# First mixer step unrolled on the tensor, scalar and vector engines; a new reuse gate for the experts' output buffer

A Trainium2 kernel in raw Bass, reviewed for correctness before it was run.

## The reference

~~~python
import jax, jax.numpy as jnp
from jax import lax
import numpy as np
D_MODEL = 1024
BATCH = 1
SEQ = 2048
DEPTH = 1
DEC_BATCH = 1
DEC_SEQ = 32
PAST_LEN = 256
CHUNK = 64
D_CONV = D_MODEL // 2
D_LRU = D_MODEL - D_CONV
N_LRU_HEADS = 8
LRU_HEAD_DIM = D_LRU // N_LRU_HEADS
CONV_A_WIDTH = 3
CONV_B_WIDTH = 4
LRU_C = 8.0
N_GROUPS = 4
EXPERTS_PER_GROUP = 4
N_EXPERTS = N_GROUPS * EXPERTS_PER_GROUP
TOP_K_INNER = 2
D_EXPERT = D_MODEL // 4
D_IN_PROJ = 3 * D_CONV + 2 * D_LRU
ALPHA = (2.0 * DEPTH) ** 0.25
BETA = (8.0 * DEPTH) ** -0.25
LN_EPS = 1e-5
kernel_name = "hybrid_conv_rglru_hiermoe_stream_step"
def layer_norm(x, g, b):
    xf = x.astype(jnp.float32)
    mu = jnp.mean(xf, axis=-1, keepdims=True)
    var = jnp.mean(jnp.square(xf - mu), axis=-1, keepdims=True)
    return ((xf - mu) * lax.rsqrt(var + LN_EPS) * g.astype(jnp.float32)
            + b.astype(jnp.float32)).astype(x.dtype)
def causal_depthwise_conv(u, prev, w):
    width = w.shape[0]
    T = u.shape[1]
    up = jnp.concatenate([prev.astype(u.dtype), u], axis=1)
    y = up[:, 0:T] * w[0]
    for k in range(1, width):
        y = y + up[:, k:k + T] * w[k]
    return y, up[:, up.shape[1] - (width - 1):]
def rg_lru(xc, h_prev, wa, ba, wx, bx, lam):
    bsz, T, _ = xc.shape
    xh = xc.reshape(bsz, T, N_LRU_HEADS, LRU_HEAD_DIM)
    r = jax.nn.sigmoid(jnp.einsum('bthi,hij->bthj', xh, wa).reshape(bsz, T, D_LRU) + ba)
    i = jax.nn.sigmoid(jnp.einsum('bthi,hij->bthj', xh, wx).reshape(bsz, T, D_LRU) + bx)
    log_a = -LRU_C * r.astype(jnp.float32) * jax.nn.softplus(-lam.astype(jnp.float32))
    a = jnp.exp(log_a)
    b = jnp.sqrt(-jnp.expm1(2.0 * log_a)) * (i * xc).astype(jnp.float32)
    b = b.at[:, 0].add(a[:, 0] * h_prev.astype(jnp.float32))
    def combine(left, right):
        a1, b1 = left
        a2, b2 = right
        return a1 * a2, a2 * b1 + b2
    _, h = lax.associative_scan(combine, (a, b), axis=1)
    return h.astype(xc.dtype), h[:, -1].astype(h_prev.dtype)
def hybrid_mixer(x, conv_a_prev, conv_b_prev, h_prev, w_in, conv_a_w, conv_b_w,
                 conv_b_bias, lru_wa, lru_ba, lru_wx, lru_bx, lru_lambda, w_out):
    proj = x @ w_in
    gate_b, gate_c, val_a, val_b, gate_lru = jnp.split(
        proj, [D_CONV, 2 * D_CONV, 3 * D_CONV, 3 * D_CONV + D_LRU], axis=-1)
    u = gate_c * val_a
    uc, new_conv_a = causal_depthwise_conv(u, conv_a_prev, conv_a_w)
    y_a = gate_b * uc
    xc, new_conv_b = causal_depthwise_conv(val_b, conv_b_prev, conv_b_w)
    xc = xc + conv_b_bias
    h, new_h = rg_lru(xc, h_prev, lru_wa, lru_ba, lru_wx, lru_bx, lru_lambda)
    y_b = h * jax.nn.gelu(gate_lru)
    out = jnp.concatenate([y_a, y_b], axis=-1) @ w_out
    return out, new_conv_a.astype(conv_a_prev.dtype), new_conv_b.astype(conv_b_prev.dtype), new_h
def hier_moe(x, w_router_group, w_router_expert, moe_w1, moe_w3, moe_w2):
    shp = x.shape
    xt = x.reshape(-1, D_MODEL)
    p_grp = jax.nn.softmax((xt @ w_router_group).astype(jnp.float32), axis=-1)
    g_idx = jnp.argmax(p_grp, axis=-1)
    g_gate = jnp.take_along_axis(p_grp, g_idx[:, None], axis=-1)
    e_logits = (xt @ w_router_expert).astype(jnp.float32).reshape(-1, N_GROUPS, EXPERTS_PER_GROUP)
    e_logits = jnp.take_along_axis(e_logits, g_idx[:, None, None], axis=1)[:, 0]
    top_v, top_i = lax.top_k(e_logits, TOP_K_INNER)
    top_w = jax.nn.softmax(top_v, axis=-1) * g_gate
    expert_id = g_idx[:, None] * EXPERTS_PER_GROUP + top_i
    gates = jnp.sum(jax.nn.one_hot(expert_id, N_EXPERTS, dtype=jnp.float32)
                    * top_w[..., None], axis=1)
    h = jax.nn.silu(jnp.einsum('nd,edf->nef', xt, moe_w1)) * jnp.einsum('nd,edf->nef', xt, moe_w3)
    h = h * gates.astype(h.dtype)[..., None]
    y = jnp.einsum('nef,efd->nd', h, moe_w2)
    return y.reshape(shp)
def trunk_layer(x, conv_a_prev, conv_b_prev, h_prev, ln1_g, ln1_b, w_in, conv_a_w,
                conv_b_w, conv_b_bias, lru_wa, lru_ba, lru_wx, lru_bx, lru_lambda, w_out,
                ln2_g, ln2_b, w_router_group, w_router_expert, moe_w1, moe_w3, moe_w2):
    m, nca, ncb, nh = hybrid_mixer(x, conv_a_prev, conv_b_prev, h_prev, w_in, conv_a_w,
                                   conv_b_w, conv_b_bias, lru_wa, lru_ba, lru_wx, lru_bx,
                                   lru_lambda, w_out)
    x = layer_norm(ALPHA * x + m, ln1_g, ln1_b)
    x = layer_norm(ALPHA * x + hier_moe(x, w_router_group, w_router_expert, moe_w1, moe_w3, moe_w2),
                   ln2_g, ln2_b)
    return x, nca, ncb, nh
def setup_inputs(seed: int = 0) -> dict:
    key = jax.random.key(seed)
    ks = jax.random.split(key, 24)
    f32 = jnp.float32
    nrm = lambda k, shp, s: jax.random.normal(k, shp, f32) * s
    L = DEPTH
    u = jax.random.uniform(ks[13], (L, D_LRU), f32, 0.9, 0.999)
    a_base = u ** (1.0 / LRU_C)
    return {
        "x_prompt": nrm(ks[0], (BATCH, SEQ, D_MODEL), 1.0),
        "x_sample": nrm(ks[1], (DEC_BATCH, DEC_SEQ, D_MODEL), 1.0),
        "state_conv_a": nrm(ks[2], (L, DEC_BATCH, CONV_A_WIDTH - 1, D_CONV), 1.0),
        "state_conv_b": nrm(ks[3], (L, DEC_BATCH, CONV_B_WIDTH - 1, D_LRU), 1.0),
        "state_lru_h": nrm(ks[4], (L, DEC_BATCH, D_LRU), 0.5),
        "ln1_g": 1.0 + nrm(ks[5], (L, D_MODEL), 0.02),
        "ln1_b": nrm(ks[6], (L, D_MODEL), 0.02),
        "w_in": nrm(ks[7], (L, D_MODEL, D_IN_PROJ), D_MODEL ** -0.5),
        "conv_a_w": nrm(ks[8], (L, CONV_A_WIDTH, D_CONV), CONV_A_WIDTH ** -0.5),
        "conv_b_w": nrm(ks[9], (L, CONV_B_WIDTH, D_LRU), CONV_B_WIDTH ** -0.5),
        "conv_b_bias": nrm(ks[10], (L, D_LRU), 0.02),
        "lru_wa": nrm(ks[11], (L, N_LRU_HEADS, LRU_HEAD_DIM, LRU_HEAD_DIM), LRU_HEAD_DIM ** -0.5),
        "lru_ba": nrm(ks[12], (L, D_LRU), 0.1),
        "lru_wx": nrm(ks[14], (L, N_LRU_HEADS, LRU_HEAD_DIM, LRU_HEAD_DIM), LRU_HEAD_DIM ** -0.5),
        "lru_bx": nrm(ks[15], (L, D_LRU), 0.1),
        "lru_lambda": jnp.log(a_base) - jnp.log1p(-a_base),
        "w_out": nrm(ks[16], (L, D_MODEL, D_MODEL), BETA * D_MODEL ** -0.5),
        "ln2_g": 1.0 + nrm(ks[17], (L, D_MODEL), 0.02),
        "ln2_b": nrm(ks[18], (L, D_MODEL), 0.02),
        "w_router_group": nrm(ks[19], (L, D_MODEL, N_GROUPS), D_MODEL ** -0.5),
        "w_router_expert": nrm(ks[20], (L, D_MODEL, N_EXPERTS), D_MODEL ** -0.5),
        "moe_w1": nrm(ks[21], (L, N_EXPERTS, D_MODEL, D_EXPERT), D_MODEL ** -0.5),
        "moe_w3": nrm(ks[22], (L, N_EXPERTS, D_MODEL, D_EXPERT), D_MODEL ** -0.5),
        "moe_w2": nrm(ks[23], (L, N_EXPERTS, D_EXPERT, D_MODEL), BETA * D_EXPERT ** -0.5),
    }
def reference(x_prompt, x_sample, state_conv_a, state_conv_b, state_lru_h, ln1_g, ln1_b,
              w_in, conv_a_w, conv_b_w, conv_b_bias, lru_wa, lru_ba, lru_wx, lru_bx,
              lru_lambda, w_out, ln2_g, ln2_b, w_router_group, w_router_expert,
              moe_w1, moe_w3, moe_w2):
    bp = x_prompt.shape[0]
    yp, ys = x_prompt, x_sample
    ca_p, cb_p, h_p, ca_s, cb_s, h_s = [], [], [], [], [], []
    for l in range(DEPTH):
        w = (ln1_g[l], ln1_b[l], w_in[l], conv_a_w[l], conv_b_w[l], conv_b_bias[l],
             lru_wa[l], lru_ba[l], lru_wx[l], lru_bx[l], lru_lambda[l], w_out[l],
             ln2_g[l], ln2_b[l], w_router_group[l], w_router_expert[l],
             moe_w1[l], moe_w3[l], moe_w2[l])
        yp, a1, b1, h1 = trunk_layer(
            yp,
            jnp.zeros((bp, CONV_A_WIDTH - 1, D_CONV), state_conv_a.dtype),
            jnp.zeros((bp, CONV_B_WIDTH - 1, D_LRU), state_conv_b.dtype),
            jnp.zeros((bp, D_LRU), state_lru_h.dtype), *w)
        ys, a2, b2, h2 = trunk_layer(ys, state_conv_a[l], state_conv_b[l], state_lru_h[l], *w)
        ca_p.append(a1); cb_p.append(b1); h_p.append(h1)
        ca_s.append(a2); cb_s.append(b2); h_s.append(h2)
    return (yp, ys, jnp.stack(ca_p), jnp.stack(cb_p), jnp.stack(h_p),
            jnp.stack(ca_s), jnp.stack(cb_s), jnp.stack(h_s))
_drawn_inputs = setup_inputs
def setup_inputs(seed=0):
    import zlib
    import numpy as np
    out = dict(_drawn_inputs(seed))
    spreads = {}
    factors = {}
    for name, (base, spread) in spreads.items():
        noise = np.random.default_rng([zlib.crc32(name.encode()), seed]).standard_normal(out[name].shape)
        drawn = base * np.exp(spread * noise) if base else spread * noise
        out[name] = __import__('jax').numpy.asarray(drawn.astype(out[name].dtype))
    for name, factor in factors.items():
        out[name] = (out[name] * factor).astype(out[name].dtype)
    return out
~~~

## The kernel before

This version passed the check below.

Parts that the change does not touch are left out, as marked.

~~~python
from contextlib import ExitStack
import concourse.bass as bass
from concourse import mybir
F32 = mybir.dt.float32
F32R = mybir.dt.float32r
I32 = mybir.dt.int32
ALU = mybir.AluOpType
ACT = mybir.ActivationFunctionType
AX = mybir.AxisListType
P = 128
D = 1024
KT = D // P
SEQ, DEC = 2048, 32
TOK = SEQ + DEC
CHUNK = 416
NCH = TOK // CHUNK
HEAD = SEQ - (NCH - 1) * CHUNK
GAP = 3
EXT = HEAD + GAP + DEC
LRU_N = EXT + 1
GROUPS = 4
MT = 5
WP = MT + 1
XP = KT // 2
NT = -(-TOK // P)
TAIL = TOK - (NT - 1) * P
ROWS = NT * P
NG, NE_G, NE = 4, 4, 16
FE = 256
FT = FE // P
TOPK = 2
STEPS = (TOPK * TOK + NE * P) // P
NR = NG + NE
ALPHA = 2.0 ** 0.25
LN_EPS = 1e-5
GELU_A, GELU_B = 0.7978845608028654, 0.7978845608028654 * 0.044715
(CA0, CA1, CA2, CB0, CB1, CB2, CB3, CBIAS, RBIAS, IBIAS, LAM, HA0, HA1, HB0, HB1, HB2, HPREV, NCOL) = range(18)
SA_P, SB_P, SA_S, SB_S, SH_P, SH_S, NST = 0, 2, 5, 7, 10, 11, 12
C_ID, C_TRI, C_ONE, C_IO = 0, P, 2 * P, 3 * P
C_DEC = 4 * P
C_THR, C_TOK, C_VAL, C_INV = (C_DEC + NG + NT * i for i in range(4))
C_SEG = C_INV + NT
C_PAD = C_SEG + NT * NE
NCONST = C_PAD + 1
def mixer_phase(nc, x_t, w_in, w_lru, chan, y_scr, states):
    with ExitStack() as ctx:
        def sb(name, shape, dt=F32):
            return ctx.enter_context(nc.sbuf_tensor(name, shape, dt))
        def sem(name):
            return ctx.enter_context(nc.semaphore(name))
# ... lines 51 to 78 left out
        ps = [ctx.enter_context(nc.psum_tensor(f"ps_{n}", [P, 512], F32))
# ... lines 80 to 118 left out
        def _(pool):
            pool.dma_start(par[:], chan).then_inc(s_par, 16)
            for i in range(WP):
                if i >= 2:
                    pool.wait_ge(s_wlo, i - 1)
                dst = w_raw[:, i % 2] if i < MT else w_raw[:, i % 2, 0:2]
                src = w_in[i] if i < MT else w_lru[0]
                pool.dma_start(dst, src).then_inc(s_wraw[i % 2], 16)
            with pool.Fori(1, GROUPS) as j:
                for i in range(WP):
                    pool.wait_ge(s_wlo, j * WP + (i - 1))
                    if i < MT:
                        pool.dma_start(w_raw[:, i % 2],
                                       w_in[bass.ds(j * MT + i, 1)].rearrange("o p k n -> p (o k) n")).then_inc(s_wraw[i % 2], 16)
                    else:
                        pool.dma_start(w_raw[:, i % 2, 0:2],
                                       w_lru[bass.ds(j, 1)].rearrange("o p k n -> p (o k) n")).then_inc(s_wraw[i % 2], 16)
        @block.sync
        def _(sp):
            def load_x(c, first):
                for n in range(XP):
                    if not (first and n < 2):
                        sp.wait_ge(s_xlo, c * XP + (n - 1))
                    sp.dma_start(x_raw[:, n % 2], x_t[:, 2 * n:2 * n + 2, bass.ds(c * CHUNK, CHUNK)]).then_inc(s_xraw[n % 2], 16)
            def store_y(j, c, last):
                q = j * NCH + c
                for src, s_ready, s_out, half in ((ya, s_ya, s_ya_out, 0), (yb, s_yb, s_yb_out, GROUPS)):
                    sp.wait_ge(s_ready, q + 1)
                    row = y_scr[bass.ds(j + half, 1)].rearrange("o p t -> p (o t)")
                    if last:
                        sp.dma_start(row[:, SEQ - HEAD:SEQ], src[:, 0:HEAD]).then_inc(s_out, 16)
                        sp.dma_start(row[:, SEQ:TOK], src[:, HEAD + GAP:EXT]).then_inc(s_out, 16)
                    else:
                        sp.dma_start(row[:, bass.ds(c * CHUNK, CHUNK)], src[:, 0:CHUNK]).then_inc(s_out, 16)
            load_x(0, True)
            with sp.Fori(0, NCH - 1) as c:
                load_x(c + 1, False)
                store_y(0, c, False)
            store_y(0, NCH - 1, True)
            with sp.Fori(1, GROUPS) as j:
                with sp.Fori(0, NCH - 1) as c:
                    store_y(j, c, False)
                store_y(j, NCH - 1, True)
            sp.wait_ge(s_st, GROUPS)
            sp.dma_start(states, stash[:]).then_inc(s_st_out, 16)
            sp.wait_ge(s_st_out, 16)
            sp.wait_ge(s_ya_out, 16 * GROUPS * (NCH + 1))
            sp.wait_ge(s_yb_out, 16 * GROUPS * (NCH + 1))
        @block.tensor
        def _(pe):
            with pe.Fori(0, GROUPS) as j:
                with pe.Fori(0, NCH) as c:
                    q = j * NCH + c
                    pe.wait_ge(s_xlo, (c + 1) * XP)
                    free = (s_vb, s_c, s_u, s_ya, s_gel)
                    for i in range(MT):
                        pe.wait_ge(s_wlo, j * WP + (i + 1))
                        pe.wait_ge(free[i], q)
                        for k in range(KT):
                            for n, (w, x) in enumerate(((w_hi, x_hi), (w_hi, x_lo), (w_lo, x_hi))):
                                mm = pe.matmul(ps[i][:, 0:CHUNK], w[:, i, k], x[:, k, bass.ds(c * CHUNK, CHUNK)],
                                               start=(k == 0 and n == 0), stop=(k == KT - 1 and n == 2))
                        mm.then_inc(s_mm[i], 1)
                    pe.wait_ge(s_wlo, j * WP + WP)
                    pe.wait_ge(s_xcl, q + 1)
                    pe.wait_ge(s_thi, q)
                    for g, bank in enumerate((ps_r, ps_i)):
                        for n, (w, x) in enumerate(((l_hi, xc_hi), (l_hi, xc_lo), (l_lo, xc_hi))):
                            mm = pe.matmul(bank[:, 0:LRU_N], w[:, g], x[:], start=(n == 0), stop=(n == 2))
                    mm.then_inc(s_ri, 1)
        def raw_piece(i):
            return (w_raw[:, i % 2], w_hi[:, i], w_lo[:, i]) if i < MT else (w_raw[:, i % 2, 0:2], l_hi[:], l_lo[:])
        @block.scalar
        def _(act):
            def split_w(j, i):
                raw, hi, _ = raw_piece(i)
                act.wait_ge(s_wraw[i % 2], 16 * (j * (WP // 2) + (i // 2 + 1)))
                act.wait_ge(s_mm[i] if i < MT else s_ri, j * NCH)
                act.activation(hi, raw, ACT.Copy).then_inc(s_whi, 1)
            def split_x(c, n):
                act.wait_ge(s_xraw[n % 2], 16 * (c * (XP // 2) + (n // 2 + 1)))
                act.activation(x_hi[:, 2 * n:2 * n + 2, bass.ds(c * CHUNK, CHUNK)], x_raw[:, n % 2], ACT.Copy).then_inc(s_xhi, 1)
            def step(j, c, last, split):
                q = j * NCH + c
                col = lambda n: par[:, bass.ds(j, 1), n]
                act.wait_ge(s_mm[0], q + 1)
                act.wait_ge(s_hist, q + 1)
                for k, (s, d, n) in enumerate(segs(last)):
                    ins = act.activation(vb[:, 3 + d:3 + d + n], ps_vb[:, s:s + n], ACT.Copy)
                ins.then_inc(s_vb, 1)
                if split is not None:
                    split(0)
                n = EXT if last else CHUNK
                act.wait_ge(s_vb, q + 1)
                act.wait_ge(s_m, q)
                act.activation(xc[:, 0:n], vb[:, 0:n], ACT.Identity, scale=col(CB0), bias=col(CBIAS)).then_inc(s_tapb, 1)
                act.wait_ge(s_mm[1], q + 1)
                act.wait_ge(s_u, q)
                act.activation(gate_c[:], ps_c[:, 0:CHUNK], ACT.Copy).then_inc(s_c, 1)
                if split is not None:
                    split(1)
                act.wait_ge(s_convb, 3 * q + 3)
                act.wait_ge(s_ri, q)
                act.activation(xc_hi[:], xc[:], ACT.Copy).then_inc(s_xch, 1)
                act.wait_ge(s_u, q + 1)
                act.wait_ge(s_ya_out, 16 * (q + j))
                act.activation(ya[:, 0:n], u[:, 0:n], ACT.Copy, scale=col(CA0)).then_inc(s_tapa, 1)
                if split is not None:
                    split(2)
                    split(3)
                act.wait_ge(s_mm[4], q + 1)
                act.wait_ge(s_yb, q)
                act.activation(gel[:], ps_g[:, 0:CHUNK], ACT.Square).then_inc(s_gsq, 1)
                act.wait_ge(s_gp, 2 * q + 2)
                act.activation(gel[:], gel[:], ACT.Tanh).then_inc(s_gt, 1)
                if split is not None:
                    split(4)
                act.wait_ge(s_ri, q + 1)
                act.wait_ge(s_yb_out, 16 * (q + j))
                act.activation(yb[:], ps_r[:, 0:LRU_N], ACT.Tanh, scale=0.5, bias=hrb[:, bass.ds(j, 1)]).then_inc(s_thr, 1)
                act.wait_ge(s_b, q)
                act.activation(i_t[:], ps_i[:, 0:LRU_N], ACT.Tanh, scale=0.5, bias=hib[:, bass.ds(j, 1)]).then_inc(s_thi, 1)
                act.wait_ge(s_thr, q + 1)
                act.wait_ge(s_h, q)
                act.activation(a_t[:], yb[:], ACT.Exp, scale=nsp4[:, bass.ds(j, 1)], bias=nsp4[:, bass.ds(j, 1)]).then_inc(s_a, 1)
                act.wait_ge(s_a, q + 1)
                act.activation(yb[:], yb[:], ACT.Tanh, scale=sp4[:, bass.ds(j, 1)], bias=sp4[:, bass.ds(j, 1)]).then_inc(s_t, 1)
                if split is not None:
                    split(5)
                act.wait_ge(s_z, 2 * q + 2)
                act.activation(yb[:], yb[:], ACT.Sqrt).then_inc(s_sq, 1)
            act.wait_ge(s_sp, 1)
            act.activation(sp_t[:, 1], sp_t[:, 0], ACT.Exp, scale=-1.0).then_inc(s_spe, 1)
            split_w(0, 0)
            for n in range(XP):
                split_x(0, n)
            for i in range(1, WP):
                split_w(0, i)
            act.wait_ge(s_sp, 15)
            with act.Fori(0, NCH - 1) as c:
                for n in range(XP):
                    split_x(c + 1, n)
                step(0, c, False, None)
            step(0, NCH - 1, True, lambda i: split_w(1, i))
            with act.Fori(1, GROUPS - 1) as j:
                with act.Fori(0, NCH - 1) as c:
                    step(j, c, False, None)
                step(j, NCH - 1, True, lambda i: split_w(j + 1, i))
            with act.Fori(0, NCH - 1) as c:
                step(GROUPS - 1, c, False, None)
            step(GROUPS - 1, NCH - 1, True, None)
        @block.vector
        def _(dve):
            def split_w(j, i):
                raw, hi, lo = raw_piece(i)
                dve.wait_ge(s_whi, j * WP + (i + 1))
                dve.tensor_tensor(lo, raw, hi.bitcast(F32), ALU.subtract).then_inc(s_wlo, 1)
            def split_x(c, n):
                dve.wait_ge(s_xhi, c * XP + (n + 1))
                at = bass.ds(c * CHUNK, CHUNK)
                dve.tensor_tensor(x_lo[:, 2 * n:2 * n + 2, at], x_raw[:, n % 2],
                                  x_hi[:, 2 * n:2 * n + 2, at].bitcast(F32), ALU.subtract).then_inc(s_xlo, 1)
            def step(j, c, last, split):
                q = j * NCH + c
                n = EXT if last else CHUNK
                col = lambda m: par[:, bass.ds(j, 1), m]
                if split is not None:
# ... lines 286 to 295 left out
                dve.wait_ge(s_xch, q + 1)
                dve.tensor_tensor(xc_lo[:], xc[:], xc_hi[:].bitcast(F32), ALU.subtract).then_inc(s_xcl, 1)
                dve.wait_ge(s_c, q + 1)
                dve.wait_ge(s_mm[2], q + 1)
                dve.wait_ge(s_hist, q + 1)
                for s, d, m in segs(last):
                    ins = dve.tensor_tensor(u[:, 2 + d:2 + d + m], ps_va[:, s:s + m], gate_c[:, s:s + m], ALU.mult)
                ins.then_inc(s_u, 1)
                for k in range(1, 3):
                    if k == 1:
# ... lines 306 to 310 left out
                if split is not None:
                    split(2)
                    split(3)
                dve.wait_ge(s_mm[3], q + 1)
                dve.wait_ge(s_conva, 2 * q + 2)
                for s, d, m in segs(last):
                    ins = dve.tensor_tensor(ya[:, d:d + m], ya[:, d:d + m], ps_b[:, s:s + m], ALU.mult)
                ins.then_inc(s_ya, 1)
                if last:
                    st = lambda a, m: stash[:, bass.ds(j, 1), a:a + m].rearrange("p o m -> p (o m)")
# ... lines 321 to 327 left out
                else:
                    dve.tensor_copy(u[:, 0:2], u[:, CHUNK:CHUNK + 2])
                    dve.tensor_copy(vb[:, 0:3], vb[:, CHUNK:CHUNK + 3]).then_inc(s_tail, 1)
                    dve.wait_ge(s_tail, q + 1)
                    grp = lambda a, m: par[:, bass.ds(j, 1), a:a + m].rearrange("p o m -> p (o m)")
# ... lines 333 to 337 left out
                dve.wait_ge(s_gp, 2 * q + 1)
                dve.tensor_tensor(gel[:], gel[:], ps_g[:, 0:CHUNK], ALU.mult).then_inc(s_gp, 1)
                if split is not None:
                    split(4)
                dve.wait_ge(s_gt, q + 1)
                dve.scalar_tensor_tensor(out=gel[:], in0=gel[:], scalar=1.0, in1=ps_g[:, 0:CHUNK],
                                         op0=ALU.add, op1=ALU.mult).then_inc(s_gel, 1)
                dve.wait_ge(s_a, q + 1)
                dve.tensor_tensor(b_t[:], a_t[:], a_t[:], ALU.mult).then_inc(s_z, 1)
                dve.wait_ge(s_z, 2 * q + 1)
                dve.wait_ge(s_t, q + 1)
                dve.scalar_tensor_tensor(out=yb[:], in0=b_t[:], scalar=1.0, in1=yb[:],
                                         op0=ALU.add, op1=ALU.mult).then_inc(s_z, 1)
                dve.wait_ge(s_thi, q + 1)
                dve.scalar_tensor_tensor(out=i_t[:], in0=i_t[:], scalar=1.0, in1=xc[:],
                                         op0=ALU.add, op1=ALU.mult).then_inc(s_m, 1)
# ... lines 354 to 372 left out
                else:
                    dve.tensor_copy(h_carry[:], yb[:, CHUNK - 1:CHUNK]).then_inc(s_carry, 1)
                dve.wait_ge(s_carry, q + 2)
                dve.wait_ge(s_gel, q + 1)
                for s, d, m in segs(last):
                    ins = dve.scalar_tensor_tensor(out=yb[:, d:d + m], in0=yb[:, d:d + m], scalar=0.5, in1=gel[:, s:s + m],
# ... lines 379 to 396 left out
            dve.tensor_scalar(sp_t[:, 6], sp_t[:, 5], 1.0 / 15, None, ALU.mult).then_inc(s_sp, 1)
            for n, odd in enumerate((13, 11, 9, 7, 5, 3)):
                dve.wait_ge(s_sp, 6 + n)
                dve.scalar_tensor_tensor(out=sp_t[:, 6], in0=sp_t[:, 6], scalar=1.0 / odd, in1=sp_t[:, 5],
                                         op0=ALU.add, op1=ALU.mult).then_inc(s_sp, 1)
            dve.wait_ge(s_sp, 12)
            dve.scalar_tensor_tensor(out=sp_t[:, 6], in0=sp_t[:, 6], scalar=1.0, in1=sp_t[:, 4],
                                     op0=ALU.add, op1=ALU.mult)
            dve.tensor_scalar(sp_t[:, 7], lam, -1.0, 0.0, ALU.mult, ALU.max).then_inc(s_sp, 1)
            dve.wait_ge(s_sp, 13)
            dve.scalar_tensor_tensor(out=sp_t[:, 7], in0=sp_t[:, 6], scalar=2.0, in1=sp_t[:, 7],
                                     op0=ALU.mult, op1=ALU.add).then_inc(s_sp, 1)
            dve.wait_ge(s_sp, 14)
            dve.tensor_scalar(sp4[:], sp_t[:, 7], 4.0, None, ALU.mult)
            dve.tensor_scalar(nsp4[:], sp_t[:, 7], -4.0, None, ALU.mult)
            dve.tensor_scalar(hrb[:], par[:, :, RBIAS], 0.5, None, ALU.mult)
            dve.tensor_scalar(hib[:], par[:, :, IBIAS], 0.5, None, ALU.mult).then_inc(s_sp, 1)
            split_w(0, 0)
            for n in range(XP):
                split_x(0, n)
            for i in range(1, WP):
                split_w(0, i)
            with dve.Fori(0, NCH - 1) as c:
                for n in range(XP):
                    split_x(c + 1, n)
                step(0, c, False, None)
            step(0, NCH - 1, True, lambda i: split_w(1, i))
            with dve.Fori(1, GROUPS - 1) as j:
                with dve.Fori(0, NCH - 1) as c:
                    step(j, c, False, None)
                step(j, NCH - 1, True, lambda i: split_w(j + 1, i))
            with dve.Fori(0, NCH - 1) as c:
                step(GROUPS - 1, c, False, None)
            step(GROUPS - 1, NCH - 1, True, None)
def tiles(eng, emit):
    emit(0, 0, 0)
    emit(1, 1, 0)
    with eng.Fori(1, NT // 2) as h:
        emit(h * 2, 0, h)
        emit(h * 2 + 1, 1, h)
    emit(NT - 1, 0, NT // 2)
def project_phase(nc, y_scr, x_rows, w_out, w_router, ln, consts_in, x1_scr, acc_scr, consts, ln_sb, logits):
    with ExitStack() as ctx:
        def sb(name, shape, dt=F32):
            return ctx.enter_context(nc.sbuf_tensor(name, shape, dt))
        def sem(name):
            return ctx.enter_context(nc.semaphore(name))
# ... lines 444 to 462 left out
        ps_m = [ctx.enter_context(nc.psum_tensor(f"ps_m{i}", [P, D], F32)) for i in range(2)]
        ps_t = ctx.enter_context(nc.psum_tensor("ps_t", [P, KT, P], F32))
        ps_l = ctx.enter_context(nc.psum_tensor("ps_l", [P, 512], F32))
        s_c = sem("s_const")
        s_wraw = [sem(f"s_woraw{i}") for i in range(2)]
        s_whi, s_wlo = sem("s_wohi"), sem("s_wolo")
# ... lines 469 to 485 left out
        def _(pool):
            pool.dma_start(consts[:], consts_in).then_inc(s_c, 16)
            pool.dma_start(ln_sb[:], ln).then_inc(s_c, 16)
            pool.dma_start(wr[:], w_router).then_inc(s_c, 16)
            pool.wait_ge(s_c, 48)
            pool.memset(zero[:], 0.0).then_inc(s_z, 1)
            pool.wait_ge(s_z, 1)
# ... lines 493 to 504 left out
        def _(sp):
            def load_w(k):
                if k >= 2:
                    sp.wait_ge(s_wlo, k - 1)
                sp.dma_start(wo_raw[:, k % 2], w_out[:, k]).then_inc(s_wraw[k % 2], 16)
            def load(t, par, h, tail=False):
                n = TAIL if tail else P
                if not (isinstance(t, int) and t < 2):
# ... lines 513 to 541 left out
        def _(pe):
            def project(t, par, h):
# ... lines 544 to 546 left out
                for k in range(KT):
                    if isinstance(t, int) and t == 0:
                        pe.wait_ge(s_wlo, k + 1)
                    for n, (y, w) in enumerate(((y_hi, wo_hi), (y_hi, wo_lo), (y_lo, wo_hi))):
                        for f in range(2):
                            mm = pe.matmul(ps_m[par][:, f * 512:f * 512 + 512], y[:, par, k], w[:, k, f * 512:f * 512 + 512],
                                           start=(k == 0 and n == 0), stop=(k == KT - 1 and n == 2))
                mm.then_inc(s_m, 1)
            def turn(t, par):
                pe.wait_ge(s_x1, t + 1)
                pe.wait_ge(s_x1t, t)
                for k in range(KT):
                    mm = pe.transpose(ps_t[:, k], x1[:, par, k * P:(k + 1) * P], consts[:, C_ID:C_ID + P])
                mm.then_inc(s_tr, 1)
            def route(t, par):
                pe.wait_ge(s_x1t, t + 1)
                pe.wait_ge(s_lo, t)
                for k in range(KT):
                    mm = pe.matmul(ps_l[:, 0:NR], x1_t[:, par, k], wr[:, k], start=(k == 0), stop=(k == KT - 1))
                mm.then_inc(s_l, 1)
            pe.wait_ge(s_c, 48)
            def tile(t, par, h):
                project(t, par, h)
# ... lines 570 to 619 left out
        def _(dve):
# ... lines 621 to 623 left out
            def logits_out(t):
                dve.wait_ge(s_l, t + 1)
                dve.tensor_copy(logits[:, bass.ds(t, 1)].rearrange("p o n -> p (o n)"), ps_l[:, 0:NR]).then_inc(s_lo, 1)
            def tile(t, par, h, more=True, pad=False):
                dve.wait_ge(s_m, t + 1)
                dve.wait_ge(s_x[par], h * 16 + 16)
# ... lines 630 to 657 left out
            dve.memset(eps[:], LN_EPS)
            dve.wait_ge(s_c, 48)
            split_y(0, 0)
            for k in range(KT):
                dve.wait_ge(s_whi, k + 1)
                dve.tensor_tensor(wo_lo[:, k], wo_raw[:, k % 2], wo_hi[:, k].bitcast(F32), ALU.subtract).then_inc(s_wlo, 1)
                if k == 1:
                    split_y(1, 1)
# ... lines 666 to 675 left out
def route_phase(nc, consts, logits, ids, gates, plan):
    with ExitStack() as ctx:
        def sb(name, shape, dt=F32):
            return ctx.enter_context(nc.sbuf_tensor(name, shape, dt))
        def sem(name):
            return ctx.enter_context(nc.semaphore(name))
# ... lines 682 to 708 left out
        ps_pos = ctx.enter_context(nc.psum_tensor("ps_pos", [P, 512], F32))
        ps_tot = ctx.enter_context(nc.psum_tensor("ps_tot", [P, 512], F32))
        ps_tab = ctx.enter_context(nc.psum_tensor("ps_tab", [P, 512], F32))
# ... lines 712 to 728 left out
        def _(pe):
# ... lines 730 to 733 left out
            def put(t, first, last):
                for c in range(TOPK):
                    pe.wait_ge(s_hot, t * TOPK + (c + 1))
                    pe.matmul(ps_tab[:, 0:2 * STEPS], at_lo[:, c], at_hi[:, c].rearrange("p a s -> p (a s)"),
                              start=(first and c == 0), stop=(last and c == 1)).then_inc(s_put, 1)
            put(0, True, False)
            with pe.Fori(1, NT - 1) as t:
# ... lines 741 to 831 left out
def experts_phase(nc, x1_scr, acc_scr, w13, w2, consts, ids, gates, plan):
    with ExitStack() as ctx:
        def sb(name, shape, dt=F32):
            return ctx.enter_context(nc.sbuf_tensor(name, shape, dt))
        def sem(name):
            return ctx.enter_context(nc.semaphore(name))
# ... lines 838 to 853 left out
        ps_x = ctx.enter_context(nc.psum_tensor("ps_x", [P, KT, P], F32))
        ps_h = [ctx.enter_context(nc.psum_tensor(f"ps_h{i}", [P, 2 * FE], F32)) for i in range(2)]
        ps_ht = ctx.enter_context(nc.psum_tensor("ps_ht", [P, 4, P], F32))
        ps_o = [ctx.enter_context(nc.psum_tensor(f"ps_o{i}", [P, 512], F32)) for i in range(2)]
# ... lines 858 to 869 left out
        def steps(eng, emit):
# ... lines 871 to 876 left out
            emit(STEPS - 1, 1, STEPS // 2 - 1, False, True)
        def early(s, n):
            return isinstance(s, int) and s < n
        def late(s, n):
# ... lines 881 to 891 left out
        def _(pool):
# ... lines 893 to 904 left out
            def add(s, par):
                pool.wait_ge(s_add, s * 16)
                pool.tensor_copy(id_s[:, par:par + 1], ids[:, bass.ds(s, 1)]).then_inc(s_ids, 1)
                pool.wait_ge(s_ids, 1)
                pool.wait_ge(s_ids, s + 1)
                pool.wait_ge(s_oa, s + 1)
                pool.wait_ge(s_ov, s + 1)
                pool.indirect_dma_start(acc_scr, bass.IndirectOffsetOnAxis(id_s[:, par:par + 1], 0),
                                        out[:, par], None, compute_op=ALU.add).then_inc(s_add, 16)
            def step(s, par, h, first, last):
                if not late(s, 2):
                    gather(s + 2, par, h + 1)
# ... lines 917 to 921 left out
            add(STEPS - 1, (STEPS - 1) % 2)
            pool.wait_ge(s_add, STEPS * 16)
        @block.tensor
        def _(pe):
            def turn(s, par, h):
                pe.wait_ge(s_xg[par], h * 16 + 16)
                pe.wait_ge(s_xlo, s)
                for k in range(KT):
                    mm = pe.transpose(ps_x[:, k], xg[:, par, k * P:(k + 1) * P], consts[:, C_ID:C_ID + P])
                mm.then_inc(s_tx, 1)
            def output(s, expert):
                at = expert % 2
# ... lines 934 to 937 left out
                for k in range(FT):
                    for n, (x, w) in enumerate(((ht_hi, w2_hi), (ht_hi, w2_lo), (ht_lo, w2_hi))):
                        for f in range(2):
                            mm = pe.matmul(ps_o[f][:], x[:, k],
                                           w[:, bass.ds(at, 1), k, f * 512:f * 512 + 512].rearrange("p o n -> p (o n)"),
                                           start=(k == 0 and n == 0), stop=(k == FT - 1 and n == 2))
                mm.then_inc(s_o, 1)
            def step(s, par, h, first, last):
                expert = pe.value_load(plan[0:1, 0, bass.ds(s, 1)], min_val=0, max_val=NE - 1)
                at = expert % 2
                if not last:
                    turn(s + 1, 1 - par, h if par == 0 else h + 1)
                pe.wait_ge(s_xlo, s + 1)
                pe.wait_ge(s_13lo, expert * 2 + 2)
                if not early(s, 2):
                    pe.wait_ge(s_hid, s - 1)
                for k in range(KT):
                    for n, (x, w) in enumerate(((xt_hi, w13_hi), (xt_hi, w13_lo), (xt_lo, w13_hi))):
                        mm = pe.matmul(ps_h[par][:], x[:, par, k], w[:, bass.ds(at, 1), k].rearrange("p o n -> p (o n)"),
                                       start=(k == 0 and n == 0), stop=(k == KT - 1 and n == 2))
                mm.then_inc(s_h, 1)
                if not first:
                    output(s - 1, pe.value_load(plan[0:1, 0, bass.ds(s - 1, 1)], min_val=0, max_val=NE - 1))
                pe.wait_ge(s_hid, s + 1)
                for k in range(FT):
                    mm = pe.transpose(ps_ht[:, k], hid[:, k * P:(k + 1) * P], consts[:, C_ID:C_ID + P])
                mm.then_inc(s_th, 1)
            turn(0, 0, 0)
            steps(pe, step)
            output(STEPS - 1, pe.value_load(plan[0:1, 0, STEPS - 1:STEPS], min_val=0, max_val=NE - 1))
        HK = KT // 2
        @block.scalar
        def _(act):
            def split13(n, at):
                act.wait_ge(s_r13, n * 16 + 16)
                for i in range(2):
                    act.activation(w13_hi[:, at, i * HK:i * HK + HK].rearrange("p o k n -> p (o k) n"),
                                   w13_raw[:, i * HK:i * HK + HK], ACT.Copy).then_inc(s_13hi, 1)
            def split2(n, at):
                act.wait_ge(s_r2, n * 16 + 16)
                act.activation(w2_hi[:, at].rearrange("p o k n -> p (o k) n"), w2_raw[:], ACT.Copy).then_inc(s_2hi, 1)
            def h_hi(s):
                act.wait_ge(s_th, s + 1)
                act.activation(ht_hi[:], ps_ht[:, 0:FT], ACT.Copy).then_inc(s_hhi, 1)
            def x_hi(s, par):
                act.wait_ge(s_tx, s + 1)
                if not early(s, 2):
                    act.wait_ge(s_h, s - 1)
                act.activation(xt_hi[:, par], ps_x[:], ACT.Copy).then_inc(s_xhi, 1)
            def out_half(s, par):
                act.wait_ge(s_o, s + 1)
                if not early(s, 2):
                    act.wait_ge(s_add, (s - 1) * 16)
                act.activation(out[:, par, 0:512], ps_o[0][:], ACT.Copy).then_inc(s_oa, 1)
            def step(s, par, h, first, last):
                expert = act.value_load(plan[0:1, 0, bass.ds(s, 1)], min_val=0, max_val=NE - 1)
                split = act.value_load(plan[0:1, 1, bass.ds(s, 1)], min_val=0, max_val=1)
                at = bass.ds((expert + 1) % 2, 1)
                if not first:
                    h_hi(s - 1)
                if not last:
                    x_hi(s + 1, 1 - par)
                with act.If(split):
                    split13(expert + 1, at)
                act.wait_ge(s_h, s + 1)
                act.wait_ge(s_hid, s)
                act.activation(sil[:], ps_h[par][:, 0:FE], ACT.Silu).then_inc(s_sil, 1)
                if not first:
                    out_half(s - 1, 1 - par)
                with act.If(split):
                    split2(expert + 1, at)
                act.wait_ge(s_sil, s + 1)
            split13(0, bass.ds(0, 1))
            split2(0, bass.ds(0, 1))
            x_hi(0, 0)
            steps(act, step)
            h_hi(STEPS - 1)
            out_half(STEPS - 1, (STEPS - 1) % 2)
        @block.vector
        def _(dve):
            def split13(n, at):
                for i in range(2):
                    dve.wait_ge(s_13hi, n * 2 + (i + 1))
                    rows = slice(i * HK, i * HK + HK)
                    dve.tensor_tensor(w13_lo[:, at, rows].rearrange("p o k n -> p (o k) n"), w13_raw[:, rows],
                                      w13_hi[:, at, rows].rearrange("p o k n -> p (o k) n").bitcast(F32),
                                      ALU.subtract).then_inc(s_13lo, 1)
            def split2(n, at):
                dve.wait_ge(s_2hi, n + 1)
                dve.tensor_tensor(w2_lo[:, at].rearrange("p o k n -> p (o k) n"), w2_raw[:],
                                  w2_hi[:, at].rearrange("p o k n -> p (o k) n").bitcast(F32),
                                  ALU.subtract).then_inc(s_2lo, 1)
            def h_lo(s):
                dve.wait_ge(s_hhi, s + 1)
                dve.tensor_tensor(ht_lo[:], ps_ht[:, 0:FT], ht_hi[:].bitcast(F32), ALU.subtract).then_inc(s_hlo, 1)
            def x_lo(s, par):
                dve.wait_ge(s_xhi, s + 1)
                dve.tensor_tensor(xt_lo[:, par], ps_x[:], xt_hi[:, par].bitcast(F32), ALU.subtract).then_inc(s_xlo, 1)
            def out_half(s, par):
                dve.wait_ge(s_o, s + 1)
                if not early(s, 2):
                    dve.wait_ge(s_add, (s - 1) * 16)
                dve.tensor_copy(out[:, par, 512:D], ps_o[1][:]).then_inc(s_ov, 1)
            def step(s, par, h, first, last):
                expert = dve.value_load(plan[0:1, 0, bass.ds(s, 1)], min_val=0, max_val=NE - 1)
                split = dve.value_load(plan[0:1, 1, bass.ds(s, 1)], min_val=0, max_val=1)
                at = bass.ds((expert + 1) % 2, 1)
                if not first:
                    h_lo(s - 1)
                if not last:
                    x_lo(s + 1, 1 - par)
                with dve.If(split):
                    split13(expert + 1, at)
                dve.wait_ge(s_sil, s + 1)
                dve.wait_ge(s_th, s)
                dve.scalar_tensor_tensor(out=hid[:], in0=sil[:], scalar=gates[:, bass.ds(s, 1)],
                                         in1=ps_h[par][:, FE:2 * FE], op0=ALU.mult, op1=ALU.mult).then_inc(s_hid, 1)
                if not first:
                    out_half(s - 1, 1 - par)
                with dve.If(split):
                    split2(expert + 1, at)
                dve.wait_ge(s_hid, s + 1)
            split13(0, bass.ds(0, 1))
            split2(0, bass.ds(0, 1))
            x_lo(0, 0)
            steps(dve, step)
            h_lo(STEPS - 1)
            out_half(STEPS - 1, (STEPS - 1) % 2)
def finish_phase(nc, acc_scr, y_out, ln_sb):
    with ExitStack() as ctx:
        def sb(name, shape, dt=F32):
            return ctx.enter_context(nc.sbuf_tensor(name, shape, dt))
        def sem(name):
            return ctx.enter_context(nc.semaphore(name))
# ... lines 1072 to 1126 left out
def program(nc, x_t, x_rows, w_in, w_lru, chan, w_out, w_router, ln, w13, w2, consts_in, y_out, states):
    y_scr = nc.dram_tensor("y_scr", (KT, P, ROWS), F32, kind="Internal").ap()
    x1_scr = nc.dram_tensor("x1_scr", (ROWS + P, D), F32, kind="Internal").ap()
    acc_scr = nc.dram_tensor("acc_scr", (ROWS + P, D), F32, kind="Internal").ap()
    mixer_phase(nc, x_t, w_in, w_lru, chan, y_scr, states)
    with (nc.sbuf_tensor("consts_sb", [P, NCONST], F32) as consts, nc.sbuf_tensor("ln_sb", [P, 4, D], F32) as ln_sb,
          nc.sbuf_tensor("logits", [P, NT, NR], F32) as logits, nc.sbuf_tensor("ids", [P, STEPS], I32) as ids,
          nc.sbuf_tensor("gates", [P, STEPS], F32) as gates, nc.sbuf_tensor("plan", [1, 2, STEPS], I32) as plan):
# ... lines 1135 to 1186 left out
_INS = ("x_t", "x_rows", "w_in", "w_lru", "chan", "w_out", "w_router", "ln", "w13", "w2", "consts")
_OUTS = (("y_out", (TOK, D)), ("states", (P, GROUPS, NST)))
def kernel(**inputs):
# ... lines 1190 to 1195 left out
    args = [nc.dram_tensor(f"in_{n}", arrays[f"in_{n}"].shape, F32, kind="ExternalInput").ap() for n in _INS]
    args += [nc.dram_tensor(f"out_{n}", shape, F32, kind="ExternalOutput").ap() for n, shape in _OUTS]
# ... lines 1198 to 1202 left out
~~~

## The change

The first step of the mixer (group 0, chunk 0) is taken out of the hardware loops on the tensor, scalar and vector engines, so that it is emitted with constant addresses and semaphore values. The loops then start at trip 1, and the order of work stays as it was. In the experts phase the two halves of the output copy no longer wait on the scatter DMA's own semaphore. They wait on `s_ids`, which the Pool engine raises only after it has seen the earlier scatter finish.

~~~diff
--- before.py
+++ after.py
@@ -165,28 +165,33 @@
             sp.wait_ge(s_ya_out, 16 * GROUPS * (NCH + 1))
             sp.wait_ge(s_yb_out, 16 * GROUPS * (NCH + 1))
         @block.tensor
         def _(pe):
-            with pe.Fori(0, GROUPS) as j:
+            def step(j, c):
+                q = j * NCH + c
+                pe.wait_ge(s_xlo, (c + 1) * XP)
+                free = (s_vb, s_c, s_u, s_ya, s_gel)
+                for i in range(MT):
+                    pe.wait_ge(s_wlo, j * WP + (i + 1))
+                    pe.wait_ge(free[i], q)
+                    for k in range(KT):
+                        for n, (w, x) in enumerate(((w_hi, x_hi), (w_hi, x_lo), (w_lo, x_hi))):
+                            mm = pe.matmul(ps[i][:, 0:CHUNK], w[:, i, k], x[:, k, bass.ds(c * CHUNK, CHUNK)],
+                                           start=(k == 0 and n == 0), stop=(k == KT - 1 and n == 2))
+                    mm.then_inc(s_mm[i], 1)
+                pe.wait_ge(s_wlo, j * WP + WP)
+                pe.wait_ge(s_xcl, q + 1)
+                pe.wait_ge(s_thi, q)
+                for g, bank in enumerate((ps_r, ps_i)):
+                    for n, (w, x) in enumerate(((l_hi, xc_hi), (l_hi, xc_lo), (l_lo, xc_hi))):
+                        mm = pe.matmul(bank[:, 0:LRU_N], w[:, g], x[:], start=(n == 0), stop=(n == 2))
+                mm.then_inc(s_ri, 1)
+            step(0, 0)
+            with pe.Fori(1, NCH) as c:
+                step(0, c)
+            with pe.Fori(1, GROUPS) as j:
                 with pe.Fori(0, NCH) as c:
-                    q = j * NCH + c
-                    pe.wait_ge(s_xlo, (c + 1) * XP)
-                    free = (s_vb, s_c, s_u, s_ya, s_gel)
-                    for i in range(MT):
-                        pe.wait_ge(s_wlo, j * WP + (i + 1))
-                        pe.wait_ge(free[i], q)
-                        for k in range(KT):
-                            for n, (w, x) in enumerate(((w_hi, x_hi), (w_hi, x_lo), (w_lo, x_hi))):
-                                mm = pe.matmul(ps[i][:, 0:CHUNK], w[:, i, k], x[:, k, bass.ds(c * CHUNK, CHUNK)],
-                                               start=(k == 0 and n == 0), stop=(k == KT - 1 and n == 2))
-                        mm.then_inc(s_mm[i], 1)
-                    pe.wait_ge(s_wlo, j * WP + WP)
-                    pe.wait_ge(s_xcl, q + 1)
-                    pe.wait_ge(s_thi, q)
-                    for g, bank in enumerate((ps_r, ps_i)):
-                        for n, (w, x) in enumerate(((l_hi, xc_hi), (l_hi, xc_lo), (l_lo, xc_hi))):
-                            mm = pe.matmul(bank[:, 0:LRU_N], w[:, g], x[:], start=(n == 0), stop=(n == 2))
-                    mm.then_inc(s_ri, 1)
+                    step(j, c)
         def raw_piece(i):
             return (w_raw[:, i % 2], w_hi[:, i], w_lo[:, i]) if i < MT else (w_raw[:, i % 2, 0:2], l_hi[:], l_lo[:])
         @block.scalar
         def _(act):
@@ -254,9 +259,12 @@
                 split_x(0, n)
             for i in range(1, WP):
                 split_w(0, i)
             act.wait_ge(s_sp, 15)
-            with act.Fori(0, NCH - 1) as c:
+            for n in range(XP):
+                split_x(1, n)
+            step(0, 0, False, None)
+            with act.Fori(1, NCH - 1) as c:
                 for n in range(XP):
                     split_x(c + 1, n)
                 step(0, c, False, None)
             step(0, NCH - 1, True, lambda i: split_w(1, i))
@@ -415,9 +423,12 @@
             for n in range(XP):
                 split_x(0, n)
             for i in range(1, WP):
                 split_w(0, i)
-            with dve.Fori(0, NCH - 1) as c:
+            for n in range(XP):
+                split_x(1, n)
+            step(0, 0, False, None)
+            with dve.Fori(1, NCH - 1) as c:
                 for n in range(XP):
                     split_x(c + 1, n)
                 step(0, c, False, None)
             step(0, NCH - 1, True, lambda i: split_w(1, i))
@@ -985,10 +996,10 @@
                     act.wait_ge(s_h, s - 1)
                 act.activation(xt_hi[:, par], ps_x[:], ACT.Copy).then_inc(s_xhi, 1)
             def out_half(s, par):
                 act.wait_ge(s_o, s + 1)
-                if not early(s, 2):
-                    act.wait_ge(s_add, (s - 1) * 16)
+                if not early(s, 1):
+                    act.wait_ge(s_ids, s)
                 act.activation(out[:, par, 0:512], ps_o[0][:], ACT.Copy).then_inc(s_oa, 1)
             def step(s, par, h, first, last):
                 expert = act.value_load(plan[0:1, 0, bass.ds(s, 1)], min_val=0, max_val=NE - 1)
                 split = act.value_load(plan[0:1, 1, bass.ds(s, 1)], min_val=0, max_val=1)
@@ -1034,10 +1045,10 @@
                 dve.wait_ge(s_xhi, s + 1)
                 dve.tensor_tensor(xt_lo[:, par], ps_x[:], xt_hi[:, par].bitcast(F32), ALU.subtract).then_inc(s_xlo, 1)
             def out_half(s, par):
                 dve.wait_ge(s_o, s + 1)
-                if not early(s, 2):
-                    dve.wait_ge(s_add, (s - 1) * 16)
+                if not early(s, 1):
+                    dve.wait_ge(s_ids, s)
                 dve.tensor_copy(out[:, par, 512:D], ps_o[1][:]).then_inc(s_ov, 1)
             def step(s, par, h, first, last):
                 expert = dve.value_load(plan[0:1, 0, bass.ds(s, 1)], min_val=0, max_val=NE - 1)
                 split = dve.value_load(plan[0:1, 1, bass.ds(s, 1)], min_val=0, max_val=1)
~~~

## The check

The check is the build for the chip, then a run in the instruction-level simulator with its race detector on. The run must end, and the outputs must be finite and agree with the reference within bounds. The ways it can end:

A. it passes
B. a data race: two accesses to the same memory (SBUF, PSUM or DRAM) that nothing orders, a PSUM bank conflict among them
C. a semaphore race: a wait that different increments can meet, or an increment or clear that is not ordered with a wait and can change what the wait sees
D. deadlock or hang: instructions wait on each other for ever, whether the build finds the cycle, the simulator stops, or the run times out
E. NaN or inf turns up in an output or on the way
F. wrong values: finite, but they differ from the reference by more than the check allows
G. a read of memory that was never written or still holds another tile's data, or an access out of bounds
H. the build refuses the kernel: no space, an operand or instruction that the hardware rules do not allow, or a check of the builder such as low-precision accumulation
I. the chip stops the program with an error

## The review, before the run

**Reuse of `out[:, par]` in the experts phase (highest risk).** The writers are `out_half(s)` on ScalarE (columns 0:512) and on VectorE (512:D). The reader is the scatter DMA of `add(s)`. Slot `s % 2` was last read by `add(s-2)`, so the write needs `s_add >= (s-1)*16`, which the old line stated directly.

The new line is `wait_ge(s_ids, s)`. Increment number s of `s_ids` comes from the `tensor_copy` in `add(s-1)`. That copy stands behind `pool.wait_ge(s_add, s * 16)`, which for s-1 is `(s-1)*16`. With s = 5, `s_ids >= 5` needs the copy of `add(4)`, which needs `s_add >= 64`, so scatters 0 to 3 have landed. Slot 1 was last read by scatter 3.

The chain is DMA, then the Pool wait, then the Pool copy's completion, then the ScalarE or VectorE wait. Every link is a semaphore, and each scatter is awaited before the next is issued. The Trainium skill's DMA page says that only the full count of 16 proves landing; the Pool wait uses full multiples.

**Purity of `s_ids`.** The Pool code that holds `gather` is partly hidden. If `gather` also raised `s_ids`, the new gate would open early. But `add` itself uses `pool.wait_ge(s_ids, s + 1)` to protect the DMA's read of `id_s`. Two extra counts from the first gathers would have made that wait empty in the version that passed. One increment per `add` is the consistent reading. Increments are serial, since each `add` waits for its own count. The counter may run one ahead of a waiter, as `s_add` could before.

**Deadlock through the new gate.** The copy in `add(s-1)` comes before that call's waits on `s_oa` and `s_ov`, so it needs only scatter s-2, hence `out_half(s-2)`. Pool must also reach `add(s-1)`, which appears to stand in Pool step s behind `gather(s+2)`. That gather needs its `xg` slot released by `turn(s)`. `out_half(s)` already waits for `s_o >= s+1`, and PE issues `output(s)` in step s+1, after `turn(s+2)`. No cycle.

Ends: `out_half(0)` is emitted with an int and skips the wait. `out_half(1)` needs the copy of `add(0)`, which waits on zero. STEPS is 6208 // 128 = 48. `out_half(47)` needs `s_ids >= 47`, from `add(46)`, which precedes the trailing `add(47)`.

**Mixer unrolling.** NCH is 2080 / 416 = 5.
- PE runs (0,0), then c = 1..4, then groups 1..3 with c = 0..4: 20 steps with the same q sequence.
- ScalarE and VectorE run `split_x(1, n)`, step (0,0), then c = 1..3 with `split_x(c+1, n)`, then step (0,4). Chunks 2, 3 and 4 are each split once, and the order matches the old loop.
- The sync and Pool queues are unchanged, so counts on `s_xraw`, `s_xlo`, `s_wlo` and `s_mm` still agree.
- PE's body is moved verbatim into `step(j, c)`: same `start`/`stop` flags, banks and `then_inc` lines.

**Static forms.** Waits for zero already occur with constants: `split_w(0, i)` waits on `j * NCH` = 0, and `turn(0, 0, 0)` on PE waits for `s_xlo` at 0. `bass.ds(0, CHUNK)` is used by `split_x(0, n)`, and j = 0 is already static in `step(0, c, ...)`. The combination of static c with `last=False` is new, but the branches turn on `last` and `split`; visible code uses c only through q.

**PSUM and numerics.** Bank reuse is still gated by `free[i]`, `s_thi` and `s_xcl`. No arithmetic, dtype or accumulation order changes. Nothing new is read before it is written: chunk 0 and chunk 1 are split before they are needed.

**Least trusted place.** The `s_ids` gate, because it relies on a transitive ordering through Pool and on hidden `gather` lines. The argument from `add`'s own wait closes it.

Chances: A 93%, B 2%, C 1.5%, D 1.5%, E 0.2%, F 0.5%, G 0.3%, H 0.9%, I 0.1%.

Forecast: A

## The result

The version passed the check.

## Which parts matter

Each of these was run through the same check:

- the change without its part at lines 169 to 188 (from `with pe.Fori(0, GROUPS) as j:`) of the kernel before: passed the check
- the change without its part at lines 989 to 990 (from `if not early(s, 2):`) of the kernel before: passed the check
- the change without its part at lines 1038 to 1039 (from `if not early(s, 2):`) of the kernel before: passed the check

## Why

**The output buffer's new gate.** `out_half(s)` writes `out[:, par]`, and the last reader of that slot is the scatter of `add(s-2)`. The removed line waited on the scatters directly: `wait_ge(s_add, (s - 1) * 16)`. The new line is `wait_ge(s_ids, s)`.

In the code printed, the s-th increment of `s_ids` comes from the copy in `add(s-1)`; no other printed line raises it. In code order that call first executes `pool.wait_ge(s_add, s * 16)`, which for that call is `(s-1)*16`. Next it runs the `tensor_copy` with `.then_inc(s_ids, 1)`, then the waits on `s_oa` and `s_ov`, and last the DMA.

So `s_ids >= s` proves that scatters 0 to s-2 have landed, which is the fact the old line proved. For s = 47, the last step, the gate needs the copy of `add(46)`. That copy stands behind `s_add >= 736`, so the 46 scatters 0 to 45 are done, and scatter 45 was the last reader of slot 1.

**One scatter at a time.** Each `add` waits for all earlier scatters before it can issue its own, so completions of two scatters cannot mix in `s_add`. That also keeps the increments of `s_ids` in order.

**No cycle inside `add`.** The copy that opens `out_half(s)` stands in `add(s-1)` above that call's waits on `s_oa` and `s_ov`. It needs scatter s-2, which waits on the halves of step s-2 and on nothing printed from a later step. `out_half(1)` now needs the copy of `add(0)`, whose wait on `s_add` is zero.

**Small slips here, not run.** With `wait_ge(s_ids, s - 1)` the gate would prove scatters only to s-3, so the write could meet scatter s-2 still reading the slot. The same proof would be lost if Pool's wait on `s_add` moved below the copy.

**The mixer's first step.** The tensor engine now runs `step(0, 0)`, four trips from `pe.Fori(1, NCH)`, and 3 × 5 more. That is 20 steps with q = 0 to 19, as before, and all waits are functions of j, c and q. ScalarE and VectorE split chunk 1 in the peeled part and chunks 2, 3 and 4 in trips c = 1 to 3, so each chunk is split once.

A slip here, not run: leave out the peeled `split_x(1, n)` on both engines. ScalarE's first loop trip would wait in `split_x(2, 0)` for `s_xraw[0] >= 80`. The sync queue would have stopped earlier in its order, in `load_x` of chunk 1 at n = 2, waiting for `s_xlo >= 5` with the count at 4 and `s_xraw[0]` at 48. VectorE's later splits, which raise `s_xlo`, need ScalarE first, so nothing would move.

**What the runs decide.** The whole change passed. It also passed with the tensor engine's loops left as they were, with the old gate on ScalarE, and with the old gate on VectorE. Old and new gates therefore worked side by side in this check, and the engines' loop shapes did not have to match while the sequence of counts did.

**What is not settled.** Part of the Pool code around `gather` and `add` is left out, so its order rests on the passes. The ScalarE and VectorE mixer parts were not run separately. Nothing shown measures speed.

## On a chip

The new gate rests on the scatter's full semaphore count meaning that the DMA has finished with its source; the Trainium skill's page "DMA: Bandwidth & Descriptors" supports that for the full 16. The same page says that a row index repeated inside one accumulating scatter keeps only one addend on trn2, and the code printed does not show whether the indices within a scatter are unique. That question predates the change, and no chip run is shown.

## The review in hindsight

The forecast was right. The deciding step was the one that put a number on the gate: "With s = 5, `s_ids >= 5` needs the copy of `add(4)`, which needs `s_add >= 64`, so scatters 0 to 3 have landed." It turned an indirect wait into the same statement as the removed one. The review then checked that the copy stands above the waits on `s_oa` and `s_ov`, which rules out a cycle through those two waits.

The count of the mixer's steps and of the split chunks was also done with numbers, and the runs agree with it.

The weakest link was the purity of `s_ids`, argued from the fact that extra counts "would have made that wait empty in the version that passed". That is an inference from a pass, not a line of code, and the review marked the place as least trusted.

## What to carry to other kernels

When a wait on a DMA's semaphore is replaced by a wait on another engine's counter, find every instruction that raises the counter, read which wait stands above each in that engine's order, and put a real step number through the chain. Then check that none of these instructions stands below a wait for the very work being gated. When a first trip is peeled from a loop, list the counts of every engine over the peeled part and the remaining trips; the loop shapes of two engines may differ, so compare the sequence of waits, increments and addresses rather than the shapes.
